# A change to a kernel

A Trainium2 kernel in Tile. Each change is traced through the code before it is run; then its result is given, and at the end why.

## The inputs

From the reference program:

~~~python
D_MODEL = 1024
BATCH = 1
SEQ = 512
DEPTH = 1
DEC_BATCH = 1
DEC_SEQ = 1024
PAST_LEN = 128
D_RNN = D_MODEL
N_LRU_HEADS = 8
LRU_BLOCK = D_RNN // N_LRU_HEADS
LRU_C = 8.0
CONV_A_WIDTH = 4
CONV_A_LEFT = 2
D_FNET = D_MODEL // 2
N_FNET_GROUPS = 4
FNET_GROUP = D_FNET // N_FNET_GROUPS
D_FF = 2816
CONV_F_WIDTH = 3
CONV_F_LEFT = 1
N_MOD = 6
RMS_EPS = 1e-6
D_IN = 2 * D_RNN + D_FNET + 2 * D_MODEL
kernel_name = "hybrid_rglru_fnet_convffn_encoder"
_drawn_inputs = setup_inputs
def setup_inputs(seed: int = 0) -> dict:
    key = jax.random.key(seed)
    ks = jax.random.split(key, 32)
    f32 = jnp.float32
    nrm = lambda k, shape, scale: jax.random.normal(k, shape, f32) * scale
    p = jax.random.uniform(ks[13], (DEPTH, 2, D_RNN), f32, 0.9, 0.999)
    return {
        'x_prompt': nrm(ks[0], (BATCH, SEQ, D_MODEL), 1.0),
        'x_sample': nrm(ks[1], (DEC_BATCH, DEC_SEQ, D_MODEL), 1.0),
        'c_prompt': nrm(ks[2], (BATCH, D_MODEL), 1.0),
        'c_sample': nrm(ks[3], (DEC_BATCH, D_MODEL), 1.0),
        'w_ada': nrm(ks[4], (DEPTH, D_MODEL, N_MOD * D_MODEL), D_MODEL ** -0.5),
        'b_ada': nrm(ks[5], (DEPTH, N_MOD * D_MODEL), 0.02),
        'g_pre_mix': 1.0 + nrm(ks[6], (DEPTH, D_MODEL), 0.02),
        'w_in': nrm(ks[7], (DEPTH, D_MODEL, D_IN), D_MODEL ** -0.5),
        'conv_w': nrm(ks[8], (DEPTH, CONV_A_WIDTH, D_RNN), CONV_A_WIDTH ** -0.5),
        'conv_b': nrm(ks[9], (DEPTH, D_RNN), 0.02),
        'w_lru_a': nrm(ks[10], (DEPTH, 2, N_LRU_HEADS, LRU_BLOCK, LRU_BLOCK), LRU_BLOCK ** -0.5),
        'b_lru_a': nrm(ks[11], (DEPTH, 2, D_RNN), 0.02),
        'w_lru_x': nrm(ks[12], (DEPTH, 2, N_LRU_HEADS, LRU_BLOCK, LRU_BLOCK), LRU_BLOCK ** -0.5),
        'b_lru_x': nrm(ks[14], (DEPTH, 2, D_RNN), 0.02),
        'lru_lambda': jnp.log(p) - jnp.log1p(-p),
        'w_a_out': nrm(ks[15], (DEPTH, D_RNN, D_MODEL), D_RNN ** -0.5),
        'w_b_out': nrm(ks[16], (DEPTH, D_FNET, D_MODEL), D_FNET ** -0.5),
        'w_o': nrm(ks[17], (DEPTH, D_MODEL, D_MODEL), D_MODEL ** -0.5),
        'g_post_mix': 1.0 + nrm(ks[18], (DEPTH, D_MODEL), 0.02),
        'g_pre_ffn': 1.0 + nrm(ks[19], (DEPTH, D_MODEL), 0.02),
        'w_up': nrm(ks[20], (DEPTH, D_MODEL, 2 * D_FF), D_MODEL ** -0.5),
        'ffn_conv_w': nrm(ks[21], (DEPTH, CONV_F_WIDTH, 2 * D_FF), CONV_F_WIDTH ** -0.5),
        'ffn_conv_b': nrm(ks[22], (DEPTH, 2 * D_FF), 0.02),
        'w_down': nrm(ks[23], (DEPTH, D_FF, D_MODEL), D_FF ** -0.5),
        'g_post_ffn': 1.0 + nrm(ks[24], (DEPTH, D_MODEL), 0.02),
    }
def setup_inputs(seed=0):
    import zlib
    import numpy as np
    out = dict(_drawn_inputs(seed))
    spreads = {}
    factors = {'g_pre_mix': 4.285,
     'conv_b': 2.863,
     'b_lru_a': 8.0,
     'b_lru_x': 8.0,
     'g_post_mix': 5.209,
     'g_pre_ffn': 13.772,
     'ffn_conv_b': 16.051,
     'g_post_ffn': 20.907}
    for name, (base, spread) in spreads.items():
        noise = np.random.default_rng([zlib.crc32(name.encode()), seed]).standard_normal(out[name].shape)
        drawn = base * np.exp(spread * noise) if base else spread * noise
        out[name] = __import__('jax').numpy.asarray(drawn.astype(out[name].dtype))
    for name, factor in factors.items():
        out[name] = (out[name] * factor).astype(out[name].dtype)
    return out
~~~

## The kernel

This version passes the check below. Parts that the changes do not touch are left out, as marked.

~~~python
import math
from contextlib import ExitStack
import numpy as np
import concourse.bass as bass
import concourse.tile as tile
from concourse import mybir
from concourse._compat import with_exitstack
F32 = mybir.dt.float32
F32R = mybir.dt.float32r
AF = mybir.ActivationFunctionType
ALU = mybir.AluOpType
PSUM = bass.MemoryType.PSUM
DRAM = bass.MemoryType.DRAM
D = 1024
KT = D // 128
HEADS = 8
# ... lines 17 to 23 stand in the diff
BIG_BUFS = 40
RAW_BUFS = 3
HL_BUFS = 4
AHEAD = 3
LOAD_AHEAD = 5
V_CONVW = 0
V_CONVB = 32
V_BLRU = 40
V_LAM = 72
V_GPM = 88
V_GOM = 96
V_GPF = 104
V_GOF = 112
V_BADA = 120
V_FW = 168
V_FB = 300
V_C = 344
V_END = 360
class Seq:
    def __init__(self, name, idx, n, x, y):
        self.name, self.idx, self.n, self.x, self.y = name, idx, n, x, y
        self.nf = 1024 // n
# ... lines 46 to 53 stand in the diff
        self.raw = self.hi = self.lo = None
class Step:
    def __init__(self, mm=None, post=None, unit=None, pre=None, loads=()):
        self.mm, self.post, self.unit, self.pre, self.loads = mm, post, unit, pre, loads
class Enc:
    def __init__(self, ctx, tc, a, outs):
        self.tc, self.nc, self.a = tc, tc.nc, a
        self.const = ctx.enter_context(tc.tile_pool(name="const", bufs=1))
        self.sb = ctx.enter_context(tc.tile_pool(name="sb", bufs=1))
        self.psp = ctx.enter_context(tc.tile_pool(name="psp", bufs=4, space=PSUM))
# ... lines 64 to 71 left out
    def nm(self, s):
        self.uid += 1
        return f"{s}{self.uid}"
    def big(self, shape, dtype=F32, name="b"):
        return self.sb.tile(shape, dtype, tag="big", bufs=BIG_BUFS, name=self.nm(name))
    def small(self, cols=1):
        return self.sb.tile([128, cols], F32, tag="small", bufs=32, name=self.nm("sm"))
    def ps(self, shape):
        return self.psp.tile(shape, F32, tag="ps", bufs=4, name=self.nm("ps"))
    def dram(self, shape, name):
        return self.dr.tile(shape, F32, tag=name, name=name)
    def split(self, hi, lo, src, act=False, keep=None):
        nc = self.nc
        if act:
            nc.scalar.activation(out=hi, in_=src, func=AF.Copy)
        else:
            nc.vector.tensor_copy(hi, src)
        nc.vector.tensor_tensor(out=lo, in0=src[:, 0:keep], in1=hi[:, 0:keep].bitcast(F32), op=ALU.subtract)
    def split_all(self, pairs):
        nc = self.nc
        for out, src in pairs:
            nc.scalar.activation(out=out[:, 0, :], in_=src, func=AF.Copy)
        for out, src in pairs:
            nc.vector.tensor_tensor(out=out[:, 1, :], in0=src, in1=out[:, 0, :].bitcast(F32), op=ALU.subtract)
    def load_unit(self, u):
        u.raw = self.sb.tile([128, u.cols], F32, tag="raw", bufs=RAW_BUFS, name=self.nm("raw"))
        self.nc.sync.dma_start(out=u.raw, in_=u.src)
    def prep_unit(self, u):
        hl = self.sb.tile([128, 2, u.cols], F32R, tag="hl", bufs=HL_BUFS, name=self.nm("hl"))
        u.hi, u.lo = hl[:, 0, :], hl[:, 1, :]
        src = u.raw
# ... lines 103 to 114 left out
        self.split(u.hi, u.lo, src, act=u.on_act)
    def defer(self, fn, d):
        self.late.append((self.now + d, fn))
    def begin(self, steps):
        self.steps = steps
        self.units = [s for s in steps if s.unit is not None or s.pre is not None]
        self.ld = self.pp = self.rl = 0
# ... lines 122 to 163 left out
    def mmul(self, *args, **kw):
        self.nc.tensor.matmul(*args, **kw)
# ... lines 166 to 169 left out
    def fm_mm(self, outs, u, col0, xh, xl, first=True, last=True):
        nk = len(xh)
        for k in range(nk):
            for q, (w, x) in enumerate(self.passes(u, xh, xl)):
                for out, cols in outs:
                    self.mmul(
                        out, lhsT=w[:, col0 + k * 128:col0 + (k + 1) * 128], rhs=x[k][:, cols],
                        start=(first and k == 0 and q == 0), stop=(last and k == nk - 1 and q == 2))
    def km_mm(self, outs, lhs, u, nk, ncol, first, last):
        for j in range(nk):
            for o, out in enumerate(outs):
                lh, ll = lhs(j, o)
                w = slice(j * ncol, (j + 1) * ncol)
                for q, (l, r) in enumerate(((lh, u.hi), (lh, u.lo), (ll, u.hi))):
# ... lines 184 to 194 stand in the diff
            u = Unit(table[m], KT * 128, on_act=on_act)
# ... lines 196 to 202 stand in the diff
    def setup(self):
# ... lines 204 to 210 stand in the diff
        self.mhalf = self.const.tile([128, 1], F32, name="mhalf")
        self.halfb = self.const.tile([128, 32], F32, name="halfb")
        self.k2 = self.const.tile([128, 16], F32, name="k2")
        self.nk4 = self.const.tile([128, 16], F32, name="nk4")
        self.mod = self.const.tile([128, 6, 2, 8], F32, name="mod")
        self.gs = self.const.tile([128, 2, 2, 8], F32, name="gs")
        self.gtg = self.const.tile([128, 2, 2, 8], F32, name="gtg")
        self.cact = self.const.tile([128, 8, 16, 2], F32, name="cact")
        nc.sync.dma_start(out=self.vec, in_=a["vec"])
        nc.sync.dma_start(out=self.ident, in_=a["ident"])
    def setup_vec(self):
# ... lines 222 to 225 left out
        odd = self.odd.bitcast(F32).rearrange("p (k o) -> p k o", o=2)
# ... lines 227 to 233 left out
        src = sc.rearrange("p (k o s) -> p k o s", o=1, s=2).to_broadcast([128, 8, 16, 2])
# ... lines 235 to 238 left out
        ab, e, den, s, q, pl = (self.small(16) for _ in range(6))
# ... lines 240 to 256 left out
        raw = []
        def ld():
            for s in range(2):
                raw.append(self.big([128, 1024], name="c"))
                nc.sync.dma_start(out=raw[s], in_=self.a["c"][s:s + 1, :].to_broadcast([128, 1024]))
        def post():
            for s in range(2):
                t = self.cvec[s] = self.big([128, 1024], name="cs")
                nc.scalar.activation(out=t, in_=raw[s], func=AF.Tanh, scale=0.5)
                nc.vector.scalar_tensor_tensor(out=t, in0=t, scalar=1.0, in1=raw[s], op0=ALU.add, op1=ALU.mult)
            raw.clear()
        return Step(loads=[ld], post=post)
    def ada_steps(self, job):
        nc = self.nc
        box = {}
        def ld(k):
            def f():
                box[k] = self.big([128, 1024], name="ada")
                nc.sync.dma_start(out=box[k], in_=self.a["w_adaT"][job - 2, k])
            return f
        def dot(k, s):
            def f():
                w = box.pop(k) if s else box[k]
                out = w if s else self.big([128, 1024], name="adap")
                nc.vector.scalar_tensor_tensor(
                    out=out, in0=w, scalar=0.5, in1=self.cvec[s], op0=ALU.mult, op1=ALU.mult,
                    accum_out=self.mod[:, job, s, k:k + 1])
            return f
        def out():
            bias = self.vec[:, V_BADA + job * 8:V_BADA + job * 8 + 8]
            sub, kind = divmod(job, 3)
# ... lines 288 to 299 left out
        steps = [Step(loads=[] if s else [ld(k)], post=dot(k, s)) for k in range(8) for s in range(2)]
# ... lines 301 to 306 left out
        ps = self.ps([16, 128])
        self.trans(ps, self.gtg[:, sub].rearrange("p s k -> p (s k)"), self.ident)
        sb = self.sb.tile([16, 128], F32, tag="gaterow", bufs=1, name=self.nm("gr"))
# ... lines 310 to 312 left out
    def gate_steps(self, sq, sub, box):
        def ld():
            box["gate"] = self.big([128, 1024], name="gate")
            src = self.grow[sub].rearrange("(s k) c -> s (k c)", s=2)[sq.idx:sq.idx + 1, :]
            self.nc.sync.dma_start(out=box["gate"], in_=src.to_broadcast([128, 1024]))
        return [Step(post=ld)]
    def fold_loads(self):
        nc = self.nc
        nc.sync.dma_start(out=self.fold, in_=self.a["fold"])
        tiles = []
        for g in range(4):
            tiles.append(self.big([128, 1024], name="wxbt"))
            nc.sync.dma_start(out=tiles[g], in_=self.a["wxbT"][g])
        return tiles
    def fold_in(self, tiles, out, ks):
# ... lines 328 to 345 stand in the diff
        ss = self.small()
        rs = self.small()
        xn = self.big([128, 1024], name="xn")
        nc.scalar.activation(out=xn, in_=x, func=AF.Square, accum_out=ss)
        self.rstd(rs, ss)
        def scale():
            if later:
                nc.scalar.activation(out=xn, in_=x, func=AF.Copy, scale=rs[:, 0:1])
            else:
                nc.vector.tensor_scalar(out=xn, in0=x, scalar1=rs[:, 0:1], scalar2=None, op0=ALU.mult)
# ... lines 356 to 365 left out
    def h_steps(self, sq, src, sub, box, quads=False):
# ... lines 367 to 369 left out
        rows = []
        def ld(t):
            def f():
                x = self.big([128, 1024], name="x")
                nc.sync.dma_start(out=x, in_=src[t * 128:(t + 1) * 128, :])
                rows.append(x)
            return f
        def norm(t):
            return lambda: xn.append(self.norm_rows(rows[t], True))
        def tr(g):
            def f():
                ps = self.ps([128, sq.nf, sq.n])
                for i in range(sq.nf):
                    k = g * sq.nf + i
                    for t in range(sq.tt):
# ... lines 385 to 412 stand in the diff
                    self.split(t[:, 0, :], t[:, 1, :], h[:, 0, c * 512:(c + 1) * 512])
                    box.setdefault((g // 4, c), []).append(t)
            return f
        a = [Step(loads=[ld(t)], post=norm(t)) for t in range(sq.tt)]
        b = [Step(mm=tr(g)) for g in range(sq.groups)]
        return a, b
    def lead_in(self, sq, src, jobs, hb, sizes):
        nc, a = self.nc, self.a
        hb["hi"], hb["lo"] = [], []
        x, xn, ada, w, ps, tr, sb = [], [], {}, {}, {}, {}, {}
        parts = [(sum(sizes[:i]), nk) for i, nk in enumerate(sizes)]
        def load(q):
            k0, nk = parts[q]
            cols = slice(k0 * 128, (k0 + nk) * 128)
# ... lines 427 to 437 left out
        def split_w(q, j, wait=False):
            cols = sq.nf * parts[q][1] * 128
# ... lines 440 to 449 left out
        def ada_mm(q):
# ... lines 451 to 455 left out
            tiles = ada.pop(q)
# ... lines 457 to 466 left out
        def ada_out(q):
            k0, nk = parts[q]
# ... lines 469 to 471 left out
            rows = sb.pop(q)
# ... lines 473 to 475 left out
            for s in (sq.idx, 1 - sq.idx):
# ... lines 477 to 484 left out
                nc.vector.scalar_tensor_tensor(
                    out=self.gs[:, 0, s, k0:k0 + nk], in0=self.mod[:, 1, s, k0:k0 + nk], scalar=1.0,
                    in1=self.vec[:, V_GPM + k0:V_GPM + k0 + nk], op0=ALU.add, op1=ALU.mult)
        def turn(q, i):
            k0, nk = parts[q]
            nk = min(2, nk - i)
            tr[q, i] = self.ps([128, nk, 512])
            for f in range(nk):
                k = k0 + i + f
                for t in range(4):
                    self.trans(tr[q, i][:, f, t * 128:(t + 1) * 128], xn[t][:, k * 128:(k + 1) * 128], self.ident)
# ... lines 496 to 512 stand in the diff
                    then()
        taps = self.fold_loads()
        for t in range(4):
            x.append(self.big([128, 1024], name="x"))
            nc.sync.dma_start(out=x[t], in_=src[t * 128:(t + 1) * 128, :])
        load(0)
        self.setup_vec()
        load(1)
        wxf = []
        for t in range(4):
            xn.append(self.norm_rows(x[t], False))
# ... lines 524 to 533 left out
        for q, (k0, nk) in enumerate(parts):
# ... lines 535 to 580 left out
        hi = self.big([128, sq.nf, n], F32R, name="xch")
        lo = self.big([128, sq.nf, n], F32R, name="xcl")
        self.split(hi, lo, xc)
        box[g] = (xc, hi, lo)
    def lru_step(self, sq, g, box, hs):
        nc = self.nc
        n, nf = sq.n, sq.nf
        cols = nf * 512
        u = Unit(self.a["w_lru_" + sq.name][g], cols)
        th = {}
        def mm():
# ... lines 592 to 604 left out
            for d in range(2):
                r = th[d, 0]
                ea = self.big([128, nf, n], name="ea")
                for f in range(nf):
                    k = d * 8 + g * nf + f
                    nc.scalar.activation(out=ea[:, f, :], in_=r[:, f, :], func=AF.Exp,
                                         scale=self.nk4[:, k:k + 1], bias=self.nk4[:, k:k + 1])
                    nc.scalar.activation(out=r[:, f, :], in_=r[:, f, :], func=AF.Tanh,
                                         scale=self.k2[:, k:k + 1], bias=self.k2[:, k:k + 1])
# ... lines 614 to 641 left out
        def post():
            self.defer(s1, 0)
            self.defer(s2, 1)
            self.defer(s3, 1)
        return Step(mm=mm, post=post, unit=u)
    def spill_post(self, dst):
        def post(ps):
            t = self.big(list(ps.shape), name="sg")
            self.nc.scalar.activation(out=t, in_=ps, func=AF.Tanh, scale=0.5)
            self.defer(lambda: self.nc.sync.dma_start(out=dst, in_=t.rearrange("p f n -> p (f n)")), 1)
        return post
    def mix_heads(self, sq, hb, hs, sig, lead=0):
        xh, xl = (lambda: hb["hi"]), (lambda: hb["lo"])
        xc = {}
# ... lines 656 to 662 stand in the diff
            jobs.append(("w_xa", g, lambda ps, g=g: self.conv_a(sq, ps, g, xc)))
            jobs.append(fill.pop(0))
            if g:
                jobs += [g - 1, fill.pop(0)]
        jobs += fill[:1] + [sq.groups - 1] + fill[1:]
        steps = []
        for j in jobs[lead:]:
            if isinstance(j, int):
                steps.append(self.lru_step(sq, j, xc, hs))
# ... lines 672 to 674 left out
    def ya_steps(self, sq, hb, hs, yb):
        nc = self.nc
        steps = []
        yb["hi"], yb["lo"] = [], []
        def post(ps, g):
            gl = self.big([128, sq.nf, sq.n], name="gl")
            nc.scalar.activation(out=gl, in_=ps, func=AF.Gelu_apprx_tanh)
            nc.vector.scalar_tensor_tensor(out=gl, in0=hs[g], scalar=0.5, in1=gl, op0=ALU.mult, op1=ALU.mult)
            hs.pop(g)
            hi = self.big([128, sq.nf, sq.n], F32R, name="yh")
            lo = self.big([128, sq.nf, sq.n], F32R, name="yl")
            self.split(hi, lo, gl, act=True)
            for f in range(sq.nf):
                yb["hi"].append(hi[:, f, :])
                yb["lo"].append(lo[:, f, :])
# ... lines 690 to 780 stand in the diff
                        for o in range(2):
                            z[name, o] = self.big([128, 2, nch * HALF], F32R, name="z")
                        if len(cols) == 3:
                            z["edge"] = self.big([96, nch * HALF], F32R, name="ze")
                    at = slice(c * HALF, (c + 1) * HALF)
                    if len(cols) == 3:
# ... lines 787 to 793 stand in the diff
                steps.append(Step(mm=mm, unit=u, post=post))
        steps[-1].post, last = None, steps[-1].post
        def done():
            last()
            pq.clear()
        steps[-1].post = done
        return steps
    def merge_steps(self, sq, yb, z, sig, mg):
        nc = self.nc
        n, nf = sq.n, sq.nf
        nch = n // 512
        mid = n // 2
        steps = []
        for g in range(sq.groups):
            box = {}
            def ld(w, g=g, box=box):
                def f():
                    box[w] = self.big([128, nf, n], name="sg")
                    nc.sync.dma_start(out=box[w].rearrange("p f n -> p (f n)"), in_=sig[w, g])
                return f
            def mm_b(u, f, box=box):
                if f == 0:
                    box["u"], box["v"] = self.ps([128, 2, 512]), self.ps([128, 2, 512])
                for key, name, c0 in (("u", "cos", 0), ("v", "sin", 256)):
                    outs = []
                    for c in range(nch):
# ... lines 820 to 828 stand in the diff
                            self.mmul(out, lhsT=u.hi[0:96, 512:640], rhs=z["edge"][:, cols], start=False, stop=True)
            def join(g=g, box=box):
                if "m" in box and "y" in box:
                    m = mg[g] = box.pop("m")
                    nc.vector.tensor_tensor(out=m, in0=m, in1=box.pop("y"), op=ALU.add)
            def post_b(box=box, join=join):
                vs = self.big([128, 2, HALF], name="vs")
                y = self.big([128, nf, n], name="yb")
                uu, vv = box.pop("u"), box.pop("v")
# ... lines 838 to 878 left out
    def rows_steps(self, sq, table, act, gate, src, dst, last=False, fsrc=None):
        nc = self.nc
        nku = table.shape[1]
        steps = []
        for t0 in range(0, sq.tt, 4):
# ... lines 884 to 899 left out
                    def mm(u=u, ku=ku, hold=hold, box=box):
                        if ku == 0:
                            box["ps"] = [self.ps([128, 2, 512]) for _ in range(2)]
                        outs = [box["ps"][o // 2][:, o % 2, :] for o in range(4)]
                        hi, lo = hold.pop("x")
                        def lhs(j, o):
                            return hi[:, j, o * 128:(o + 1) * 128], lo[:, j, o * 128:(o + 1) * 128]
                        self.km_mm(outs, lhs, u, 2, 512, ku == 0, ku == nku - 1)
# ... lines 908 to 910 left out
                            def f():
                                act[k] = self.big([128, 1, 1024], name="fq")
                                nc.sync.dma_start(out=act[k][:, 0, :], in_=fsrc[k])
# ... lines 914 to 917 left out
                            def f():
                                xres[o] = self.big([128, 1024], name="xr")
                                nc.sync.dma_start(out=xres[o], in_=src[(t0 + o) * 128:(t0 + o + 1) * 128, :])
# ... lines 921 to 950 left out
                    def post(half=half, evict=evict, finish=finish):
                        evict((0, 1))
                        evict((2, 3))
                        if half == 1:
                            for o in range(4):
                                self.defer(finish(o), o // 2 + 1)
# ... lines 957 to 964 left out
                                        def lhs(j, _):
                                            sl = slice(o * 128, (o + 1) * 128)
                                            return hi[:, j, sl], lo[:, j, sl]
# ... lines 968 to 978 left out
        steps = []
# ... lines 980 to 1000 left out
                def f():
                    for key in keys:
                        x = self.big([128, 2, 512], F32R, name="hx")
                        self.split(x[:, 0, :], x[:, 1, :], box[key], act=True)
                        hb.setdefault(key, []).append(x)
                return f
            def both(join=join, sums=sums):
                join()
                sums()
# ... lines 1010 to 1013 left out
        steps = []
        table = self.a["w_up"]
# ... lines 1016 to 1018 left out
                def f():
                    box[key] = self.big([128, 1024], name="cf")
                    nc.scalar.activation(
                        out=box[key], in_=c, func=AF.Identity, scale=self.vec[:, V_FW + 3 * m + 1:V_FW + 3 * m + 2],
                        bias=self.vec[:, V_FB + m:V_FB + m + 1])
                return f
            def tap(c, m, key, t):
                def f():
                    o, i = (slice(1, 1024), slice(0, 1023)) if t == 0 else (slice(0, 1023), slice(1, 1024))
                    nc.vector.scalar_tensor_tensor(
                        out=box[key][:, o], in0=c[:, i], scalar=self.vec[:, V_FW + 3 * m + t:V_FW + 3 * m + t + 1],
                        in1=box[key][:, o], op0=ALU.mult, op1=ALU.add)
# ... lines 1031 to 1043 left out
                ps = box["ps"] = self.ps([128, 1, 1024])
# ... lines 1045 to 1102 left out
            def mm(i, x, ps, half, b=b, w=w):
                def f():
                    if i in (0, 2):
                        b[ps] = self.ps([128, 2, 512])
                    hi, lo = w.pop(i)
                    for j in range(KT // 2):
                        for q, (l, r) in enumerate(((hi, 0), (hi, 1), (lo, 0))):
                            self.mmul(
                                b[ps][:, half, :], lhsT=l[:, j * 128:(j + 1) * 128], rhs=hb[x][j][:, r, :],
                                start=(i < 4 and j == 0 and q == 0), stop=(i in (1, 4, 5, 6) and j == KT // 2 - 1 and q == 2), skip_group_check=True)
                return f
# ... lines 1114 to 1168 left out
    def up_steps(self, sq, hb, fo):
        nc = self.nc
        steps = []
        xh, xl = (lambda: hb["hi"]), (lambda: hb["lo"])
        for g in range(FT // sq.nf):
# ... lines 1174 to 1184 left out
            steps += self.fm_steps(sq, self.a["w_up"], range(g * sq.nf, (g + 1) * sq.nf), xh, xl, post_v,
                                   on_act=True)
# ... lines 1187 to 1200 left out
def place(main, side, at):
    out = []
    side = list(side)
    at = sorted(at)
# ... lines 1205 to 1211 left out
def encoder(ctx: ExitStack, tc: tile.TileContext, a, outs):
# ... lines 1213 to 1218 left out
    with tc.manual_schedule():
        e.setup()
        h1 = {"p": {}, "s": {}}
# ... lines 1222 to 1224 left out
        pq = {q: {} for q in "ps"}
        z = {q: {} for q in "ps"}
        mg = {q: {} for q in "ps"}
        gate = {(q, i): {} for q in "ps" for i in range(2)}
        fo = {q: {} for q in "ps"}
        def mix(q, heads):
            out = heads
            out += e.pq_steps(q, h1[q.name], pq[q.name])
            out += e.ya_steps(q, h1[q.name], hs[q.name], yb[q.name])
            out += e.dft_steps(q, pq[q.name], z[q.name])
            return out
        first, heads = e.mix_heads(p, h1["p"], hs["p"], sig["p"], lead=3)
        side = [e.cond_step()] + e.ada_steps(2) + [Step(), Step()] + e.gate_steps(p, 0, gate["p", 0])
        steps = mix(p, heads)
        ya = len(steps) - 10
        sa, sbt = e.h_steps(s, a["x_sample"], 0, h1["s"])
        steps += weave(e.merge_steps(p, yb["p"], z["p"], sig["p"], mg["p"]), sa, 1, 1)
        steps = place(steps, side, [ya - 10] + [ya + i // 2 for i in range(16)] + [ya + 10] + [ya + 22] * 9)
        steps += weave(e.rows_steps(p, a["w_o"], mg["p"], gate["p", 0], a["x_prompt"], x2["p"]), sbt, 0, 1)
        _, heads = e.mix_heads(s, h1["s"], hs["s"], sig["s"])
# ... lines 1245 to 1252 left out
        steps += weave(e.rows_steps(p, a["w_down"], fo["p"], gate["p", 1], x2["p"], outs[0]),
                       sa + sbt, 0, 1)
        fs = e.dram([FT, 128, 1024], "fs")
        steps += place(e.up_quads(s, h2["s"], fs, 3), e.quad_sums(h2["s"]), [0, 1, 2, 2, 3, 3, 4, 4])
        steps += weave(e.rows_steps(s, a["w_down"], fo["s"], gate["s", 1], x2["s"], outs[1], last=True, fsrc=fs),
                       e.gate_steps(s, 1, gate["s", 1]), 4, 1)
        e.begin(steps)
        e.lead_in(p, a["x_prompt"], first, h1["p"], (2, 2, 2, 2))
        e.emit()
# ... lines 1262 to 1268 stand in the diff
    out = []
# ... lines 1270 to 1289 stand in the diff
    return np.ascontiguousarray(w.reshape(k // 128, 128, m // 128, 128).transpose(2, 1, 0, 3)).reshape(m // 128, 128, k)
def _km(w):
    k = w.shape[0]
    v = w.reshape(k // 256, 2, 128, 2, 512).transpose(3, 0, 2, 1, 4)
    return np.ascontiguousarray(v).reshape(2, k // 256, 128, 1024)
def _cols(v):
    return np.ascontiguousarray(v).reshape(-1, 128).T
def layouts(i):
    f = {k: np.asarray(v) for k, v in i.items()}
# ... lines 1299 to 1301 left out
    o["wxbT"] = np.ascontiguousarray(wi[:, 2048:2560].T).reshape(4, 128, 1024)
# ... lines 1303 to 1305 left out
    o["w_o"] = _km(f["w_o"][0])
    o["w_down"] = _km(f["w_down"][0])
    lru = np.stack([f["w_lru_a"][0], f["w_lru_x"][0]], 1).transpose(2, 3, 0, 1, 4).reshape(HEADS, 128, 512)
    o["w_lru_s"] = np.ascontiguousarray(lru)
# ... lines 1310 to 1321 stand in the diff
    o["w_adaT"] = np.ascontiguousarray(f["w_ada"][0][:, 2048:].T).reshape(4, 8, 128, 1024)
    o["c"] = np.concatenate([f["c_prompt"], f["c_sample"]])
    c = np.stack([f["c_prompt"][0], f["c_sample"][0]], -1).reshape(8, 128, 2).transpose(1, 0, 2).reshape(128, 16)
    parts = [
        f["conv_w"][0].reshape(4, 8, 128).transpose(2, 1, 0).reshape(128, 32),
        _cols(f["conv_b"][0]),
        np.stack([f["b_lru_a"][0], f["b_lru_x"][0]], 1).reshape(32, 128).T,
        f["lru_lambda"][0].reshape(16, 128).T,
# ... lines 1330 to 1341 left out
def kernel(**inputs):
# ... lines 1343 to 1349 left out
    outs = [nc.dram_tensor(f"out_{i}_dram", (n, D), F32, kind="ExternalOutput").ap() for i, n in enumerate((512, 1024))]
# ... lines 1351 to 1355 left out
~~~

## The check

Each version is built for the chip and then run in the instruction-level simulator with its race detector on. The run must end, and the outputs must be finite and agree with the reference within bounds. A version can fail by a data race, a semaphore race, a deadlock, NaN or inf, wrong values, a read of memory that it has not written, or a refusal by the build. The simulator fills memory that was never written with NaN and refuses most reads of bytes that still belong to an earlier tile. Tile gives a tile its slot at its first write; tiles of one tag take their slots in the order in which the code first writes them, while other ready work may be reordered; a deadlock over slots is found when the kernel is built.

## Change 1, to the kernel above

~~~diff
--- before.py
+++ after.py
@@ -17,7 +17,8 @@
 DFF = 2816
 FT = DFF // 128
 GRP = 4
-NPQ = 516
+NPQ = 512
+NCOS = 260
 HALF = 258
 WIDE = 1032
 EPS = 1e-6
@@ -46,8 +47,7 @@
         self.tt = n // 128
         self.chunks = n // 512
         self.groups = KT // self.nf
-        self.mirror = n == 1024
-        self.pq_tiles = self.tt // 2 if self.mirror else self.tt
+        self.pq_tiles = self.tt // 2
 class Unit:
     def __init__(self, src, cols, mix=False, on_act=False, whole=True):
         self.src, self.cols, self.mix, self.on_act, self.whole = src, cols, mix, on_act, whole
@@ -184,11 +184,10 @@
                     self.mmul(
                         out, lhsT=l, rhs=r[:, w],
                         start=(first and j == 0 and q == 0), stop=(last and j == nk - 1 and q == 2))
-    def fm_chunks(self, sq, ps, f, mirror=False):
-        n = sq.n
-        cols = [slice(0, 512), slice(n, n // 2, -1) if mirror else slice(512, 1024)]
-        return [(ps[:, f, c * 512:(c + 1) * 512], cols[c]) for c in range(sq.chunks)]
-    def fm_steps(self, sq, table, tiles, xh, xl, post, on_act=False, mirror=False):
+    def fm_chunks(self, sq, ps, f):
+        cols = [slice(c * 512, (c + 1) * 512) for c in range(sq.chunks)]
+        return [(ps[:, f, c], c) for c in cols]
+    def fm_steps(self, sq, table, tiles, xh, xl, post, on_act=False):
         box = {}
         steps = []
         for f, m in enumerate(tiles):
@@ -196,7 +195,7 @@
             def mm(u=u, f=f):
                 if f == 0:
                     box["ps"] = self.ps([128, sq.nf, sq.n])
-                self.fm_mm(self.fm_chunks(sq, box["ps"], f, mirror), u, 0, xh(), xl())
+                self.fm_mm(self.fm_chunks(sq, box["ps"], f), u, 0, xh(), xl())
             steps.append(Step(mm=mm, unit=u))
         steps[-1].post = lambda: post(box.pop("ps"))
         return steps
@@ -204,7 +203,7 @@
         nc, a = self.nc, self.a
         self.wxb = self.dram([KT, 128, NPQ], "wxb")
         self.ident = self.const.tile([128, 128], F32, name="ident")
-        self.fold = self.const.tile([128, 130], F32, name="fold")
+        self.fold = self.const.tile([128, 128], F32, name="fold")
         self.vec = self.const.tile([128, V_END], F32, name="vec")
         self.ones = self.const.tile([128, 128], F32, name="ones")
         self.odd = self.const.tile([1, HALF], F32R, name="odd")
@@ -328,18 +327,17 @@
         nc = self.nc
         for k in ks:
             ps = self.ps([128, 2, 512])
-            v = ps[:, :, 0:260].rearrange("p h (g c) -> p h g c", g=2)
+            v = ps[:, 0, :].rearrange("p (g c) -> p g c", g=4)
             for g in range(4):
                 self.mmul(
-                    v[:, g // 2, g % 2, :], lhsT=tiles[g][:, k * 128:(k + 1) * 128], rhs=self.fold,
+                    v[:, g, :], lhsT=tiles[g][:, k * 128:(k + 1) * 128], rhs=self.fold,
                     start=True, stop=True)
             w = self.big([128, NPQ], name="wxf")
             nc.scalar.activation(
-                out=w[:, 0:256].rearrange("p (h g c) -> p h g c", h=2, g=2), in_=v[:, :, :, 0:64], func=AF.Copy)
+                out=w[:, 0:252].rearrange("p (g c) -> p g c", g=4), in_=v[:, :, 0:63], func=AF.Copy)
             nc.scalar.activation(
-                out=w[:, 260:516].rearrange("p (h g c) -> p h g c", h=2, g=2), in_=v[:, :, :, 64:128], func=AF.Copy)
-            nc.vector.tensor_copy(
-                w[:, 256:260].rearrange("p (h g c) -> p h g c", h=2, g=2), v[:, :, :, 128:129])
+                out=w[:, 260:512].rearrange("p (g c) -> p g c", g=4), in_=v[:, :, 65:128], func=AF.Copy)
+            nc.vector.tensor_copy(w[:, 252:260].rearrange("p (a g) -> p g a", a=2), v[:, :, 63:65])
             out.append(w)
     def norm_rows(self, x, later):
         nc = self.nc
@@ -385,28 +383,24 @@
                         self.trans(
                             ps[:, i, t * 128:(t + 1) * 128], xn[t][:, k * 128:(k + 1) * 128], self.ident)
                 n = sq.n
-                mirror = sq.mirror and sub == 0
-                w = n + 2 if mirror else n
+                w = n + 2 if sub == 0 else n
                 h = self.big([128, sq.nf, w], name="h")
-                parts = [(slice(0, 512), slice(0, 512)), (slice(513, 1025), slice(1023, 511, -1))]
                 for i in range(sq.nf):
                     k = g * sq.nf + i
-                    for o, src in parts if mirror else [(slice(0, n), slice(0, n))]:
-                        nc.scalar.activation(
-                            out=h[:, i, o], in_=ps[:, i, src], func=AF.Identity,
-                            scale=self.gs[:, sub, sq.idx, k:k + 1], bias=self.mod[:, 3 * sub, sq.idx, k:k + 1])
-                if mirror:
-                    nc.vector.tensor_copy(h[:, 0, 512:513], h[:, 0, 1024:1025])
-                    w = n + 1
+                    nc.scalar.activation(
+                        out=h[:, i, 0:n], in_=ps[:, i, :], func=AF.Identity,
+                        scale=self.gs[:, sub, sq.idx, k:k + 1], bias=self.mod[:, 3 * sub, sq.idx, k:k + 1])
                 if quads:
                     blocks(h)
                     return
-                hi = self.big([128, sq.nf, n + 2 if mirror else n], F32R, name="hh")
-                lo = self.big([128, sq.nf, n + 2 if mirror else n], F32R, name="hl")
-                self.split(hi[:, :, 0:w], lo[:, :, 0:w], h[:, :, 0:w])
+                hi = self.big([128, sq.nf, n], F32R, name="hh")
+                lo = self.big([128, sq.nf, n], F32R, name="hl")
+                self.split(hi, lo, h[:, :, 0:n])
                 for i in range(sq.nf):
                     box["hi"].append(hi[:, i, :])
                     box["lo"].append(lo[:, i, :])
+                if sub == 0:
+                    box.setdefault("h", []).append(h)
             def blocks(h):
                 for c in range(2):
                     t = self.big([128, 2, 512], F32R, name="hx")
@@ -496,17 +490,18 @@
         def modulate(q, i, then=None):
             k0, nk = parts[q]
             nk = min(2, nk - i)
-            h = self.big([128, nk, 512], name="h")
+            h = self.big([128, nk, 514], name="h")
+            hb.setdefault("h", []).append(h)
             hi = self.big([128, nk, 512], F32R, name="hh")
             lo = self.big([128, nk, 512], F32R, name="hl")
             t = tr.pop((q, i))
             for f in range(nk):
                 k = k0 + i + f
                 nc.scalar.activation(
-                    out=h[:, f, :], in_=t[:, f, :], func=AF.Identity,
+                    out=h[:, f, 0:512], in_=t[:, f, :], func=AF.Identity,
                     scale=self.gs[:, 0, sq.idx, k:k + 1], bias=self.mod[:, 0, sq.idx, k:k + 1])
             for f in range(nk):
-                self.split(hi[:, f, :], lo[:, f, :], h[:, f, :])
+                self.split(hi[:, f, :], lo[:, f, :], h[:, f, 0:512])
                 hb["hi"].append(hi[:, f, :])
                 hb["lo"].append(lo[:, f, :])
                 if f == 0 and then is not None:
@@ -656,7 +651,7 @@
         def tiles(g):
             return range(g * sq.nf, (g + 1) * sq.nf)
         def proj(nm, g, post):
-            return self.fm_steps(sq, self.a[nm], tiles(g), xh, xl, post, on_act=sq.nf == 1, mirror=sq.mirror)
+            return self.fm_steps(sq, self.a[nm], tiles(g), xh, xl, post, on_act=sq.nf == 1)
         fill = [(nm, g, self.spill_post(sig[w, g])) for g in range(sq.groups) for w, nm in enumerate(("w_ga", "w_gb"))]
         jobs = []
         for g in range(sq.groups):
@@ -690,91 +685,89 @@
         for g in range(sq.groups):
             tiles = range(g * sq.nf, (g + 1) * sq.nf)
             steps += self.fm_steps(sq, self.a["w_ya"], tiles, lambda: hb["hi"], lambda: hb["lo"],
-                                   lambda ps, g=g: post(ps, g), on_act=True, mirror=sq.mirror)
+                                   lambda ps, g=g: post(ps, g), on_act=True)
         steps[-1].post, last = None, steps[-1].post
         def done():
             last()
             hb.clear()
         steps[-1].post = done
         return steps
+    def pair_up(self, sq, hb, eo, j):
+        nc = self.nc
+        n, m = sq.n, sq.n // 2
+        for h in [hb["h"].pop(0) for _ in range(2 // sq.nf)]:
+            nc.vector.tensor_copy(h[:, :, n:n + 1], h[:, :, m:m + 1])
+            t = self.big([128, sq.nf, 2, m], name="eo")
+            back = h[:, :, n:m:-1]
+            nc.vector.tensor_tensor(out=t[:, :, 0, :], in0=h[:, :, 0:m], in1=back, op=ALU.add)
+            nc.vector.tensor_tensor(out=t[:, :, 1, :], in0=h[:, :, 0:m], in1=back, op=ALU.subtract)
+            hi = self.big([128, sq.nf, 2, m], F32R, name="eh")
+            lo = self.big([128, sq.nf, 2, m], F32R, name="el")
+            self.split(hi, lo, t, act=True)
+            eo += [(hi[:, i], lo[:, i]) for i in range(sq.nf)]
     def pq_steps(self, sq, hb, pq):
         nc = self.nc
         steps = []
-        n = sq.n
-        row = {}
-        per = 2 if sq.mirror else 4
-        for t0 in range(0, sq.pq_tiles, per):
-            for half in range(2):
-                box = {}
-                for k0 in range(0, KT, 4):
-                    src = self.wxb[k0:k0 + 4, :, half * HALF:(half + 1) * HALF].rearrange("k p c -> p k c")
-                    u = Unit(src, 4 * HALF)
-                    def mm(u=u, k0=k0, t0=t0, box=box):
-                        if k0 == 0:
-                            box["ps"] = [self.ps([128, 2, 512]) for _ in range(2)]
-                        outs = [box["ps"][o // 2][:, o % 2, 0:HALF] for o in range(4)]
-                        def lhs(j, o):
-                            a = (t0 + o // 2) * 128 + o % 2 * (n // 2) if sq.mirror else (t0 + o) * 128
-                            return [hb[w][k0 + j][:, a:a + 128] for w in ("hi", "lo")]
-                        self.km_mm(outs, lhs, u, 4, HALF, k0 == 0, k0 == KT - 4)
-                    def post(t0=t0, half=half, box=box):
-                        for t in range(t0, t0 + per):
-                            if half == 0:
-                                pq[t] = self.big([128, 2, NPQ], F32R, name="pq")
-                        cols = slice(half * HALF, (half + 1) * HALF)
-                        if not sq.mirror:
-                            self.split_all([(pq[t0 + i][:, :, cols], box["ps"][i // 2][:, i % 2, 0:HALF])
-                                            for i in range(per)])
-                            return
-                        for i in range(per):
-                            t = t0 + i
-                            q = pq[t][:, :, cols]
-                            ps = box["ps"][i]
-                            a, b = ps[:, 0, 0:HALF], self.big([128, HALF], name="pb")
-                            e = self.big([128, HALF], name="pe")
-                            nc.scalar.activation(out=b, in_=ps[:, 1, 0:HALF], func=AF.Copy)
-                            np_ = HALF if half == 0 else 4 * 64 + 4 - HALF
-                            if t == 0:
-                                if half == 0:
-                                    row["f"] = self.big([1, 260], name="row")
-                                nc.vector.tensor_tensor(
-                                    out=row["f"][:, half * HALF:half * HALF + np_], in0=a[0:1, 0:np_],
-                                    in1=b[0:1, 0:np_], op=ALU.subtract)
-                            nc.vector.tensor_tensor(out=e[:, 0:np_], in0=a[:, 0:np_], in1=b[:, 0:np_], op=ALU.add)
-                            if np_ < HALF:
-                                nc.vector.tensor_tensor(
-                                    out=e[:, np_:], in0=a[:, np_:], in1=b[:, np_:], op=ALU.subtract)
-                            self.split(q[:, 0, :], q[:, 1, :], e, act=True)
-                        if sq.mirror and t0 == 0 and half == 1:
-                            r = row.pop("f")
-                            pq["row"] = self.big([1, 2, 260], F32R, name="rowhl")
-                            nc.vector.tensor_scalar(
-                                out=r, in0=r, scalar1=0.5 / math.sqrt(n), scalar2=None, op0=ALU.mult)
-                            self.split(pq["row"][:, 0, :], pq["row"][:, 1, :], r)
-                    steps.append(Step(mm=mm, unit=u, post=post if k0 else None))
+        n, nt = sq.n, sq.pq_tiles
+        box, eo = {}, []
+        parts = (slice(0, NCOS), slice(NCOS, NPQ))
+        for j in range(KT // 2):
+            u = Unit(self.wxb[2 * j:2 * j + 2].rearrange("k p c -> p k c"), 2 * NPQ, on_act=True)
+            def mm(u=u, j=j):
+                if j == 0:
+                    box["ps"] = [self.ps([128, 2, 512]) for _ in range(nt // 2 + 1)]
+                    box["out"] = [box["ps"][t // 2][:, t % 2, :] for t in range(nt)]
+                    box["row"] = box["ps"][-1][0:1, 0, 0:NCOS]
+                for i in range(2):
+                    k = 2 * j + i
+                    hi, lo = eo.pop(0)
+                    wh, wl = u.hi[:, i * NPQ:(i + 1) * NPQ], u.lo[:, i * NPQ:(i + 1) * NPQ]
+                    end = k == KT - 1
+                    for t in range(nt):
+                        for c, cols in enumerate(parts):
+                            x = slice(t * 128, (t + 1) * 128)
+                            for q, (l, r) in enumerate(((hi, wh), (hi, wl), (lo, wh))):
+                                self.mmul(
+                                    box["out"][t][:, cols], lhsT=l[:, c, x], rhs=r[:, cols],
+                                    start=(k == 0 and c == 0 and q == 0), stop=(end and c == 1 and q == 2),
+                                    skip_group_check=True)
+                    for q, (l, r) in enumerate(((hi, wh), (hi, wl), (lo, wh))):
+                        self.mmul(box["row"], lhsT=l[:, 1, 0:1], rhs=r[:, 0:NCOS],
+                                  start=(k == 0 and q == 0), stop=(end and q == 2))
+            def post():
+                for t in range(nt):
+                    pq[t] = self.big([128, 2, NPQ], F32R, name="pq")
+                self.split_all([(pq[t], box["out"][t]) for t in range(nt)])
+                r = self.big([1, NCOS], name="row")
+                nc.scalar.activation(out=r, in_=box["row"], func=AF.Copy, scale=0.5 / math.sqrt(n))
+                pq["row"] = self.big([1, 2, NCOS], F32R, name="rowhl")
+                self.split(pq["row"][:, 0, :], pq["row"][:, 1, :], r)
+                box.clear()
+            steps.append(Step(mm=mm, unit=u, pre=lambda j=j: self.pair_up(sq, hb, eo, j),
+                              post=post if j == KT // 2 - 1 else None))
         return steps
     def dft_steps(self, sq, pq, z):
         nc = self.nc
         steps = []
         nch = sq.n // 512
         nk = sq.pq_tiles
-        parts = (("cos", (0, 128, 132)), ("sin", (260, 388)))
+        parts = (("cos", ((0, 128), (128, 256), (132, 260))), ("sin", ((260, 388), (388, 512))))
         for c in range(nch):
             for name, cols in parts:
                 box = {}
                 u = Unit(self.a[f"{name}_{sq.name}"][c], nk * HALF)
                 def mm(u=u, name=name, cols=cols, box=box):
                     box["ps"] = [self.ps([128, 2, 512]) for _ in range((len(cols) + 1) // 2)]
-                    outs = [box["ps"][o // 2][:, o % 2, 0:HALF] for o in range(len(cols))]
+                    outs = [box["ps"][o // 2][0:b - a, o % 2, 0:HALF] for o, (a, b) in enumerate(cols)]
                     def lhs(j, o):
-                        q = pq[j][:, :, cols[o]:cols[o] + 128]
+                        q = pq[j][:, :, cols[o][0]:cols[o][1]]
                         return q[:, 0, :], q[:, 1, :]
-                    edge = sq.mirror and name == "cos"
+                    edge = name == "cos"
                     self.km_mm(outs, lhs, u, nk, HALF, True, not edge)
                     if edge:
                         for o, out in enumerate(outs):
                             for w in range(2):
-                                self.mmul(out, lhsT=pq["row"][:, w, cols[o]:cols[o] + 128], rhs=self.odd,
+                                self.mmul(out, lhsT=pq["row"][:, w, cols[o][0]:cols[o][1]], rhs=self.odd,
                                           start=False, stop=w == 1)
                 def post(c=c, name=name, cols=cols, box=box):
                     if c == 0:
@@ -787,7 +780,8 @@
                         e = box["ps"][1][96:128, 0, 0:HALF]
                         for r in (0, 64):
                             nc.scalar.activation(out=z["edge"][r:r + 32, at], in_=e, func=AF.Copy)
-                    self.split_all([(z[name, o][:, :, at], box["ps"][0][:, o, 0:HALF]) for o in range(2)])
+                    rows = [slice(0, b - a) for a, b in cols]
+                    self.split_all([(z[name, o][rows[o], :, at], box["ps"][0][rows[o], o, 0:HALF]) for o in range(2)])
                     if len(cols) == 3:
                         nc.vector.tensor_tensor(
                             out=z["edge"][32:64, at], in0=e, in1=z["edge"][0:32, at].bitcast(F32), op=ALU.subtract)
@@ -820,9 +814,10 @@
                         outs.append((box[key][:, f + c, 0:HALF], slice(c * HALF, (c + 1) * HALF)))
                     for k in range(2):
                         x = z[name, k]
+                        rows = slice(0, 124 if key == "v" and k else 128)
                         for q, (w, x) in enumerate(self.passes(u, x[:, 0, :], x[:, 1, :])):
                             for out, cols in outs:
-                                self.mmul(out, lhsT=w[:, c0 + k * 128:c0 + (k + 1) * 128], rhs=x[:, cols],
+                                self.mmul(out, lhsT=w[rows, c0 + k * 128:c0 + (k + 1) * 128], rhs=x[rows, cols],
                                           start=(k == 0 and q == 0), stop=(key == "v" and k == 1 and q == 2))
                     if key == "u":
                         for out, cols in outs:
@@ -1262,7 +1257,7 @@
         e.flush()
 def _dft(n):
     k = np.arange(n // 2 + 1)
-    rows = n // 2 if n == 1024 else n
+    rows = n // 2
     m = np.arange(rows)
     ang = 2.0 * np.pi * ((m[:, None] * k[None, :]) % n) / n
     nch = n // 512
@@ -1270,20 +1265,19 @@
     for fn in (np.cos, np.sin):
         w = np.zeros((rows, nch * HALF))
         w[:, :n // 2 + 1] = fn(ang)
-        if fn is np.cos and rows < n:
+        if fn is np.cos:
             w[0, 1::2] = 0.0
         w = (w * (0.5 / math.sqrt(n))).reshape(rows // 128, 128, nch, HALF).transpose(2, 1, 0, 3)
         out.append(np.ascontiguousarray(w.astype(np.float32)).reshape(nch, 128, rows // 128 * HALF))
     return out
 def _fold():
     g = D // 2 // GRP
-    j = np.arange(g)[:, None]
-    c = np.arange(g // 2)[None, :]
-    ang = 2.0 * np.pi * ((j * c) % g) / g
-    m = np.zeros((g, 130))
-    m[:, 0:64] = np.cos(ang)
-    m[:, 64:128] = np.sin(ang)
-    m[:, 128] = np.where(np.arange(g) % 2 == 0, 1.0, -1.0)
+    ang = 2.0 * np.pi * (np.outer(np.arange(g), np.arange(1, g // 2)) % g) / g
+    m = np.zeros((g, 128))
+    m[:, 0:63] = np.cos(ang)
+    m[:, 63] = 1.0
+    m[:, 64] = np.where(np.arange(g) % 2 == 0, 1.0, -1.0)
+    m[:, 65:128] = np.sin(ang)
     return (m / math.sqrt(g)).astype(np.float32)
 def _fm(w):
     k, m = w.shape
@@ -1310,12 +1304,14 @@
     o["w_lru_p"] = np.ascontiguousarray(lru.reshape(4, 2, 128, 512).transpose(0, 2, 1, 3)).reshape(4, 128, 1024)
     wb = f["w_b_out"][0].reshape(GRP, 128, D)
     ab = np.zeros((5, 128, D), np.float32)
+    two = np.zeros((2, 256, D), np.float32)
     for g in range(GRP):
-        r = slice(64 * (g % 2), 64 * (g % 2) + 64)
-        ab[g // 2, r] = wb[g, 0:64]
-        ab[2 + g // 2, r][1:] = wb[g, 127:64:-1]
+        r = slice(63 * g, 63 * g + 63)
+        two[0, r], two[1, r] = wb[g, 1:64], wb[g, 127:64:-1]
+        two[0, 252 + g] = wb[g, 0]
         for r in (0, 32, 64):
             ab[4, r + 28 + g] = wb[g, 64]
+    ab[0:4] = two.reshape(4, 128, D)
     o["w_b"] = np.ascontiguousarray(ab.reshape(5, 128, 8, 128).transpose(2, 1, 0, 3)).reshape(8, 128, 640)
     wa = f["w_ada"][0].reshape(8, 128, 6, 1024)
     o["w_ada"] = np.ascontiguousarray(wa[:, :, 0:2].transpose(2, 0, 1, 3))
~~~

### Trace

1. Hunks in order.
 - Constants: NPQ goes from 516 to 512 and NCOS = 260 is added. `mirror` is removed, and pq_tiles = tt//2 gives 2 for p and 4 for s.
 - `fm_chunks`/`fm_steps`: natural column order for both sequences.
 - `setup`/`fold_in`/`_fold`: fold is [128,128], and each result fills one PSUM bank as 4×128.
 - `h_steps` and `modulate`: `h` gets two spare columns and is kept in `hb["h"]` (tag "big").
 - `mix_heads`/`ya_steps`: the mirror argument is dropped.
 - `pair_up` is new: tiles "eo", "eh" and "el", all tag "big".
 - `pq_steps`: 4 steps instead of 4 (p) or 8 (s), nt//2+1 PSUM tiles, skipped group checks, and a row bank.
 - `dft_steps`: row ranges with 124 sine rows. Post and merge slice rows accordingly.
 - `_dft` and `layouts`: host tables.

2. Fold. cos 1..63 go to w[0:252], and sin from v columns 65:128 goes to w[260:512], which is 4×63 = 252. `w[:, 252:260].rearrange("p (a g) -> p g a", a=2)` takes v[:, :, 63:65], so ones land at 252..255 and the alternating sign at 256..259. All 512 columns are written. Four start=True matmuls share a bank on disjoint columns, each closed in one pass. The later bit clears keep data, as the Trainium skill's PSUM page states. Closed.

3. Is the mathematics right? For m = n/2, `h[:, :, n:m:-1]` reads n, n-1, ..., m+1, which is m entries. Column n is filled by the copy of h[m], so entry 0 gives h0+h[m] and h0-h[m]. Entry j gives h[j]±h[n-j]. Cosine row 0 is zero at odd k, and the row term (h0-h[m])·0.5/sqrt(n) goes through `self.odd`. Sine row 0 is zero. For n = 512, m = 256; for n = 1024, m = 512. Column n+1 is never read. Closed.

4. PSUM in pq. box["ps"] has 3 tiles for s and 2 for p, of 4. Each output is one bank. At k=0, c=0, q=0, start=True clears the bank, and columns 260:512 at c=1 find their bits clear and overwrite. Later passes add. The row sits in a bank of its own with its own start at q=0. The M=1 output starts at partition 0. Closed.

5. dft and merge. The third cosine slice is 132:260, so its last four outputs are partitions 124..127, which hold columns 256..259. These match `ab[4, r + 28 + g]` inside e = partitions 96:128. Sine slices are 128 and 124 rows. z rows 124..127 of sin/1 stay unwritten, but merge uses `rows = slice(0, 124 if key == "v" and k else 128)` for both lhsT and rhs. In `layouts`, two[0] rows 63g..63g+62 take wb[g,1:64], 252+g takes wb[g,0], and two[1] takes wb[g,127:64:-1], all in the order of w. No NaN read arises. Closed.

6. Slot size. The largest "big" shapes are z at 2×516×4 = 4128 bytes, h at 2×514×4 = 4112 (p) and 1026×4 = 4104 (s), and eo at 4096. The slot stays 4128 and BIG_BUFS stays 40. No growth in bytes.

7. How many "big" tiles live at once? For p: 4 hi, 4 lo, 4 h and at most 4 hs, which is 16, plus eo. It fits.

8. For s, nf = 1 and groups = 8. After `h_steps` there are 8 hi and 8 lo, both needed until `ya_steps` runs `hb.clear()`. There are now also 8 h, needed until `pair_up` pops them in the pq steps. In `mix`, all heads come before pq_steps, and pq_steps before ya_steps. So 24 tiles are held through the whole of mix_heads(s), against 16 before.

9. The tail of mix_heads(s). fill has 16 entries. g=0 takes 1 and g=1..7 take 2 each, making 15, so 1 is left. `fill[:1] + [sq.groups - 1] + fill[1:]` therefore ends with lru 7 itself, directly followed by pq step 0. At lru 7, hs 0..6 are complete and read only in ya: 24 + 7 = 31. The xc tuple (xc, hi, lo) adds 3, giving 34. The four gate tiles `th[d, ...]` appear to be [128,1,1024] tiles, of which `r = th[d, 0]` is printed. Their allocation is left out. After the matmuls hi and lo of xc are free, so s1 holds 31 + 1 + 4 + ea 1 = 37, still without a spilled "sg".

10. Do the pq `pre` calls come earlier than their step? `self.units` includes steps with `pre`, and AHEAD = 3. The loop of emit is left out, but the name and the separate `pp` counter indicate that preparation runs ahead of matmuls. Each pair_up for s pops 2 h and leaves 2 eh and 2 el, a net +2, with one t in passing. With pq0 and pq1 prepared beside lru 7, the h/eo set is 4 + 8 = 12 rather than 8. The count becomes 16 + 12 + 7 + 1 + 4 + 1 = 41, before sg and any cvec. With pq2 too, it is 43.

11. Could those slots be released by work that does not wait on them? The eh/el tiles are freed only by pq matmuls, which come after lru 7. hs and hi/lo are freed only in ya, later still. The th and ea tiles must be written for hs[7]. Tiles of one tag are first written in code order, so a first write that finds all 40 slots held by readers that wait on that write, directly or through other work, can never proceed. That is a cycle over slots, found at the build.

12. Checking against the earlier form: the same point held 16 + 7 + 1 + 4 + 1 = 29 plus small items, so 40 left ample room. The added 12 uses it up.

13. A second tight place is sbt beside rows_steps(p). Before the last `tr`, xn 8 + 21 (hi, lo, h for seven groups) = 29 are live, against 22 once h was transient. To this are added mg remainders, their splits, the p gate, xr 4 and the first-half rows. That also comes near 40; the allocating lines are partly left out.

14. Weighing. Arithmetic, table layout, PSUM flags and operand shapes close. No race appears, since Tile orders the conflicting accesses here. What remains is the number of live "big" tiles in the s phase. It passes 40 by a small margin on the printed lines, with hidden parts in emit and lru_step. The forecast is a deadlock over slots at the build, with a pass as the alternative if preparation is held back or the gate tiles are fewer.

Verdict before the run: it deadlocks (chance of passing: 40 in 100).

### Result

The version deadlocked.

~~~text
DeadlockException: Deadlock detected!
Tile adap682_4323 (needed by I-4324, InstTensorScalarPtr from kernel.py::280) is waiting for a slot of tag 'big' of pool 'sb' (bufs=40); all of that tag's slots are held by ada658_4143, ada669_4268, cs223_1424, cs224_1427, ea678_4306, ea679_4310, h471_2846, h481_2896, h489_2944, h497_2992, h517_3064, h529_3118, h536_3164, h542_3208, hh472_2848, hh482_2898, hh490_2946, hh498_2994, hh518_3066, hh530_3120, hh537_3166, hh543_3210, hl473_2849, hl483_2899, hl491_2947, hl499_2995, hl519_3067, hl531_3121, hl538_3167, hl544_3211, th582_3530, th612_3777, th642_4024, th671_4271, th673_4280, th675_4289, t [cut]
Tile raw686_4386 (needed by I-4387, InstDMACopy from kernel.py::98) is waiting for a slot of tag 'raw' of pool 'sb' (bufs=3); all of that tag's slots are held by raw664_4206, raw668_4263, raw681_4321.
Tile ps702_4526 (needed by I-4528, InstMatmult from kernel.py::165) is waiting for a slot of tag 'ps' of pool 'psp' (bufs=4); all of that tag's slots are held by ps683_4332, ps688_4392, ps695_4457, ps700_4517.
If the tiles on a line above must be live at the same time, raise bufs= for their tag or give some of them another tag.
  line 1347, in kernel: with tile.TileContext(nc) as tc:
~~~

## Trying a fix

Step 8 holds: h471 to h542 are its eight kept `h` tiles, beside eight `hh` and eight `hl`, and adap682 finds the 40 big slots full; the list is cut. Rebuilding h from `hb["hi"]` and `hb["lo"]` releases them; pairing inside `mm` also removes step 10's surplus.

~~~diff
--- before.py
+++ after.py
@@ -384,6 +384,5 @@
                             ps[:, i, t * 128:(t + 1) * 128], xn[t][:, k * 128:(k + 1) * 128], self.ident)
                 n = sq.n
-                w = n + 2 if sub == 0 else n
-                h = self.big([128, sq.nf, w], name="h")
+                h = self.big([128, sq.nf, n], name="h")
                 for i in range(sq.nf):
                     k = g * sq.nf + i
@@ -400,6 +399,4 @@
                     box["hi"].append(hi[:, i, :])
                     box["lo"].append(lo[:, i, :])
-                if sub == 0:
-                    box.setdefault("h", []).append(h)
             def blocks(h):
                 for c in range(2):
@@ -491,6 +488,5 @@
             k0, nk = parts[q]
             nk = min(2, nk - i)
-            h = self.big([128, nk, 514], name="h")
-            hb.setdefault("h", []).append(h)
+            h = self.big([128, nk, 512], name="h")
             hi = self.big([128, nk, 512], F32R, name="hh")
             lo = self.big([128, nk, 512], F32R, name="hl")
@@ -696,5 +692,10 @@
         nc = self.nc
         n, m = sq.n, sq.n // 2
-        for h in [hb["h"].pop(0) for _ in range(2 // sq.nf)]:
+        for k0 in range(2 * j, 2 * j + 2, sq.nf):
+            h = self.big([128, sq.nf, n + 2], name="hr")
+            for i in range(sq.nf):
+                nc.vector.tensor_tensor(
+                    out=h[:, i, 0:n], in0=hb["hi"][k0 + i].bitcast(F32), in1=hb["lo"][k0 + i].bitcast(F32),
+                    op=ALU.add)
             nc.vector.tensor_copy(h[:, :, n:n + 1], h[:, :, m:m + 1])
             t = self.big([128, sq.nf, 2, m], name="eo")
@@ -708,5 +709,5 @@
     def pq_steps(self, sq, hb, pq):
         nc = self.nc
-        steps = []
+        steps = [Step() for _ in range(4 * (sq.chunks - 1))]
         n, nt = sq.n, sq.pq_tiles
         box, eo = {}, []
@@ -719,4 +720,5 @@
                     box["out"] = [box["ps"][t // 2][:, t % 2, :] for t in range(nt)]
                     box["row"] = box["ps"][-1][0:1, 0, 0:NCOS]
+                self.pair_up(sq, hb, eo, j)
                 for i in range(2):
                     k = 2 * j + i
@@ -744,6 +746,5 @@
                 self.split(pq["row"][:, 0, :], pq["row"][:, 1, :], r)
                 box.clear()
-            steps.append(Step(mm=mm, unit=u, pre=lambda j=j: self.pair_up(sq, hb, eo, j),
-                              post=post if j == KT // 2 - 1 else None))
+            steps.append(Step(mm=mm, unit=u, post=post if j == KT // 2 - 1 else None))
         return steps
     def dft_steps(self, sq, pq, z):
~~~

The heads of s again hold 16 tiles of h. Four empty steps for s, restoring its earlier eight, likely let the last head's deferred work finish; then 16 plus 8 `hs`, at most 5 while pairing and about 5 for conditioning make 34 of 40. The sum of hi and lo carries the precision the products already use. Risks are hidden placement of side work and PSUM, where pq for s takes three of four tiles. Chance of passing: 73 in 100.

The patched version passed the check.

The run confirms that the patch clears the deadlock; the patched version was not run on a chip. It cures the fault by ending the long life of `h`. It gives up pairing through `pre`, ahead of the matmul step, and spends one add for each 128-feature slice to rebuild `h`. No run tested the move into `mm` or the four empty steps alone; both rest on left-out lines of emit and `lru_step`.

## Why change 1 failed

By the check's rules, tiles of one tag are first written in code order; a slot stays taken until the last access to its tile. A first write whose slot can be freed only by work that waits on that write therefore stops the build. Before the change the split was the last reader of `h`, so each `h` gave its slot back before the heads of s began; 16 long-lived tiles left the 40 slots enough room.

On a chip. The build stops while the instructions are being ordered, so no program exists and nothing reaches a chip.

The trace in hindsight. The root, in step 8, is right: "24 tiles are held through the whole of mix_heads(s)". The place and the final push are wrong.

Step 10's "With pq0 and pq1 prepared beside lru 7" is false for this stop: all eight `h` are still held, and no `eo`, `eh` or `el` appears where the sorted list would show them. Step 11's "eh/el tiles are freed only by pq matmuls" concerns tiles not held here. Step 12's "The added 12 uses it up" is false for the same reason: the tiles that the change added at this stop are the eight `h`, and its 29 for the earlier form leaves out the second `ea` and the conditioning tiles too. Step 9's "ea 1" is too low: two `ea` tiles are held together. The stop comes earlier, likely with three finished `th` results rather than seven, beside conditioning work in `ada`, `cs` and `adap` tiles, which the count of 41 omits.

Steps 9, 10 and 13 leaned on left-out lines. The rows that step 13 feared all got their slots even in the failing version, and the patched version no longer keeps `h` there.

To carry over. When a change keeps a formerly transient tile until a later phase, count its copies per sequence against every step of the phases between, including side work woven in under the same tag, such as the ada and cs tiles here.
